# A change to a kernel

A Trainium2 kernel in raw Bass. Each change is traced through the code before it is run; then its result is given, and at the end why.

## The inputs

From the reference program:

~~~python
D_MODEL = 1024
BATCH = 1
SEQ = 512
DEPTH = 2
N_META = 16
BLOCK = 128
WINDOW = 128
ROPE_THETA = 10000.0
EPS = 1e-6
NEG = -1e30
SWA_HEADS = 8
SWA_KV_HEADS = 2
SWA_HEAD_DIM = 64
SWA_GROUP = SWA_HEADS // SWA_KV_HEADS
MLA_HEADS = 8
MLA_Q_RANK = 256
MLA_KV_RANK = 128
MLA_NOPE_DIM = 64
MLA_ROPE_DIM = 32
MLA_V_DIM = 64
MLA_QK_DIM = MLA_NOPE_DIM + MLA_ROPE_DIM
SWA_Q_W = SWA_HEADS * SWA_HEAD_DIM
SWA_KV_W = SWA_KV_HEADS * SWA_HEAD_DIM
MLA_OUT_W = MLA_HEADS * MLA_V_DIM
MIX_W = SWA_Q_W + MLA_OUT_W
IN_W = SWA_Q_W + 2 * SWA_KV_W + MLA_Q_RANK + MLA_KV_RANK + MLA_ROPE_DIM
D_FF = -(-8 * D_MODEL // (3 * 256)) * 256
kernel_name = "hymba_swa_sink_mla_hybrid"
_drawn_inputs = setup_inputs
def setup_inputs(seed: int = 0) -> dict:
    key = jax.random.key(seed)
    ks = jax.random.split(key, 20)
    f32 = jnp.float32
    nrm = lambda k, shape, scale: jax.random.normal(k, shape, f32) * scale
    gain = lambda k, shape: 1.0 + 0.02 * jax.random.normal(k, shape, f32)
    return {
        "x": nrm(ks[0], (BATCH, SEQ, D_MODEL), 1.0),
        "meta_tokens": nrm(ks[1], (N_META, D_MODEL), 1.0),
        "attn_norm": gain(ks[2], (DEPTH, D_MODEL)),
        "w_in": nrm(ks[3], (DEPTH, D_MODEL, IN_W), D_MODEL ** -0.5),
        "q_norm": gain(ks[4], (DEPTH, MLA_Q_RANK)),
        "w_q_up": nrm(ks[5], (DEPTH, MLA_Q_RANK, MLA_HEADS * MLA_QK_DIM), MLA_Q_RANK ** -0.5),
        "kv_norm": gain(ks[6], (DEPTH, MLA_KV_RANK)),
        "w_kv_up": nrm(ks[7], (DEPTH, MLA_KV_RANK, MLA_HEADS * (MLA_NOPE_DIM + MLA_V_DIM)),
                        MLA_KV_RANK ** -0.5),
        "sinks": nrm(ks[8], (DEPTH, SWA_HEADS), 1.0),
        "out_norm_swa": gain(ks[9], (DEPTH, SWA_Q_W)),
        "out_norm_mla": gain(ks[10], (DEPTH, MLA_OUT_W)),
        "w_o": nrm(ks[11], (DEPTH, MIX_W, D_MODEL), MIX_W ** -0.5),
        "ffn_norm": gain(ks[12], (DEPTH, D_MODEL)),
        "w_gate": nrm(ks[13], (DEPTH, D_MODEL, D_FF), D_MODEL ** -0.5),
        "w_up": nrm(ks[14], (DEPTH, D_MODEL, D_FF), D_MODEL ** -0.5),
        "w_down": nrm(ks[15], (DEPTH, D_FF, D_MODEL), D_FF ** -0.5),
        "final_norm": gain(ks[16], (D_MODEL,)),
    }
def setup_inputs(seed=0):
    import zlib
    import numpy as np
    out = dict(_drawn_inputs(seed))
    spreads = {}
    factors = {'q_norm': 5.653,
     'kv_norm': 2.779,
     'sinks': 3.827,
     'out_norm_swa': 3.731,
     'out_norm_mla': 3.743,
     'ffn_norm': 4.056,
     'final_norm': 2.84}
    for name, (base, spread) in spreads.items():
        noise = np.random.default_rng([zlib.crc32(name.encode()), seed]).standard_normal(out[name].shape)
        drawn = base * np.exp(spread * noise) if base else spread * noise
        out[name] = __import__('jax').numpy.asarray(drawn.astype(out[name].dtype))
    for name, factor in factors.items():
        out[name] = (out[name] * factor).astype(out[name].dtype)
    return out
~~~

## The kernel

This version passes the check below. Parts that the changes do not touch are left out, as marked.

~~~python
from contextlib import ExitStack
import numpy as np
import concourse.bass as bass
from concourse import mybir
F32 = mybir.dt.float32
F32R = mybir.dt.float32r
ALU = mybir.AluOpType
ACT = mybir.ActivationFunctionType
AX = mybir.AxisListType
P = 128
D_MODEL = 1024
DEPTH = 2
N_META = 16
SEQ = 512
T = N_META + SEQ
NB = SEQ // P
EPS = 1e-6
NEG = -1e30
HEADS = 8
SWA_DIM = 64
Q_RANK = 256
KV_RANK = 128
NOPE = 64
ROPE = 32
V_DIM = 64
SWA_SCALE = SWA_DIM ** -0.5
MLA_SCALE = (NOPE + ROPE) ** -0.5
D_FF = -(-8 * D_MODEL // (3 * 256)) * 256
KT = D_MODEL // P
FT = D_FF // P
UNIT = KT * P
CHUNK = T // 2
U_IN, U_KV, U_Q, U_O, U_GU, U_DOWN = 0, 10, 11, 13, 21, 21 + 2 * FT
DOWN_PARTS = (6, 6, 5, 5)
DOWN_AT = (0, 6, 12, 17)
UNITS = U_DOWN + KT * len(DOWN_PARTS)
RAW, SPLIT = 4, 2
O_UNITS = [(0, 0), (2, 0), (0, 1), (2, 1), (4, 0), (6, 0), (4, 1), (6, 1)]
S_RING, PT_BANK, O_BANK = 4, 5, 7
S_LONG = 512 - (T - P)
STAT_AT, ROOT_AT, MIX_AT = 42, 47, 49
META_AT, META_BANK = (1, 14), 4
PROJ = ["kva", "S1", "kr", "qa0", "qa1", "Skv", "KRS", "ka", "Sq", "q0", "q1", "q2", "q3", "va",
        "n0", "n1", "n2", "n3", "VA", "V0", "V1", "VM", "H0", "H1", "H2", "H3", "H4", "H5", "H6", "H7"]
ACT_DRAIN = ["n0", "n1", "n2", "n3"]
DRAIN = ["S1", "kva"] + [name for name in PROJ[2:] if name not in ACT_DRAIN]
UNIT_OF = {"kva": 0, "kr": 1, "qa0": 2, "qa1": 3, "ka": 4, "q0": 5, "q1": 6, "q2": 7, "q3": 8, "va": 9}
A_G = len(PROJ)
A_O = A_G + 2
A_F = A_O + KT
A_D = A_F + 2 * FT + 1
ACCS = A_D + KT
STAT_TILES = [KT, 1, 2, 4, 4, KT]
ST_ATTN, ST_KV, ST_Q, ST_SWA, ST_MLA, ST_FFN = range(6)
STATS = len(STAT_TILES)
C_ID, C_ONES, C_SEL, C_MASK, C_COS, C_SIN, C_TBL = 0, 128, 256, 320, 576, 576 + T, 576 + 2 * T
C_END = 576 + 3 * T
G_ATTN, G_FFN, G_Q, G_KV, G_SWA, G_MLA, G_SINK, G_LAYER = 0, 8, 16, 18, 19, 23, 27, 35
G_FINAL = DEPTH * G_LAYER
def build(nc, xT, consts, gains, w_in, w_kv, w_q, w_o, w_gate, w_up, w_down, out):
    ctx = ExitStack()
    with ctx:
        base = nc.sbuf_base
        at = [-(-base // 64) * 64]
        def place(name, shape, dt=F32, offset=None):
            size = 4 * int(np.prod(shape[1:]))
            if offset is None:
                offset = at[0]
                at[0] += -(-size // 32) * 32
            return nc.alloc_sbuf_tensor_at(name, shape, dt, offset=offset)
        def sem(name):
            return ctx.enter_context(nc.semaphore(name))
        h = place("h", [P, KT, T])
        u_hi = place("u_hi", [P, KT, T], F32R)
        u_lo = place("u_lo", [P, KT, T], F32R)
        raw = place("raw", [P, RAW, UNIT])
        w_hi = place("w_hi", [P, SPLIT, UNIT], F32R)
        w_lo = place("w_lo", [P, SPLIT, UNIT], F32R)
        x0 = at[0]
        act_hi = place("act_hi", [P, FT, T], F32R)
        act_lo = place("act_lo", [P, FT, T], F32R)
        x1 = at[0]
        at[0] = x0
        q_swa = place("q_swa", [P, 4, T])
        k_swa = place("k_swa", [P, T])
        v_swa = place("v_swa", [P, NB, P])
        v_swa_meta = place("v_swa_meta", [N_META, P])
        mix_at = at[0]
        q_mla = place("q_mla", [P, HEADS, T])
        k_mla = place("k_mla", [P, HEADS, T])
        mix_hi_a = place("mix_hi_a", [P, 4, T], F32R, offset=x0)
        mix_hi_b = place("mix_hi_b", [P, 4, T], F32R, offset=mix_at)
        mix_lo_b = place("mix_lo_b", [P, 4, T], F32R, offset=mix_at + 4 * KT * T)
        v_mla = place("v_mla", [P, NB, HEADS * V_DIM])
        v_mla_meta = place("v_mla_meta", [N_META, HEADS * V_DIM])
        soft_at = at[0]
        probs = place("probs", [P, S_RING, T + 1])
# ... lines 98 to 107 left out
        at[0] = max(at[0], x1)
# ... lines 109 to 121 left out
        rot_a = place("rot_a", [P, T])
        rot_b = place("rot_b", [P, T])
# ... lines 124 to 143 left out
        ps = ctx.enter_context(nc.psum_tensor("ps", [P, 8, 512], F32))
# ... lines 145 to 154 left out
        acc_ready = sem("acc_ready")
        drained = sem("drained")
# ... lines 157 to 159 left out
        sq_made = sem("sq_made")
        sq_added = sem("sq_added")
        var_ready = sem("var_ready")
        r_ready = sem("r_ready")
        tables_ready = sem("tables_ready")
        latent_ready = sem("latent_ready")
        ch_ready = sem("ch_ready")
        c_ready = sem("c_ready")
        swap_ready = sem("swap_ready")
        rot_step = sem("rot_step")
        krope_ready = sem("krope_ready")
        n_copied = sem("n_copied")
        s_ready = sem("s_ready")
        sink_put = sem("sink_put")
        max_ready = sem("max_ready")
        exp_ready = sem("exp_ready")
        inv_ready = sem("inv_ready")
        p_ready = sem("p_ready")
        pT_done = sem("pT_done")
        pT_copied = sem("pT_copied")
        pv_done = sem("pv_done")
        o_copied = sem("o_copied")
        m_pe = sem("m_pe")
        m_half = sem("m_half")
        m_dve = sem("m_dve")
        m_exp = sem("m_exp")
        mixf_ready = sem("mixf_ready")
        mixh_ready = sem("mixh_ready")
        mix_ready = sem("mix_ready")
        silu_done = sem("silu_done")
        prod_ready = sem("prod_ready")
        acth_ready = sem("acth_ready")
        act_ready = sem("act_ready")
        final_ready = sem("final_ready")
        stored = sem("stored")
        def unit0(L):
            return L * UNITS
        def acc0(L):
            return L * ACCS
        def stat(L, k):
            return L * STATS + k
        def made0(L, k):
            return L * sum(STAT_TILES) + sum(STAT_TILES[:k])
        def added0(L, k):
            return made0(L, k) + stat(L, k)
        def stat_acc(L, k):
            names = {ST_ATTN: "S1", ST_KV: "Skv", ST_Q: "Sq"}
            if L == DEPTH:
                return acc0(DEPTH)
            return acc0(L) + (PROJ.index(names[k]) if k in names else A_G + k - ST_SWA if k < ST_FFN else A_F + 1)
        def wait_sum_read(eng, L, k):
            if stat(L, k):
                eng.wait_ge(acc_ready, (stat_acc(L, k - 1) if k else stat_acc(L - 1, STATS - 1)) + 1)
        def wait_used(eng, n, it=0):
            L, r = divmod(n, UNITS)
            if r >= U_DOWN:
# ... lines 216 to 218 left out
                else:
                    eng.wait_ge(acc_ready, it + (acc0(L) + A_D + m + 1))
                return
            if r >= U_GU:
# ... lines 223 to 230 left out
            else:
                a = PROJ.index({U_KV: "VM", U_Q: "H3", U_Q + 1: "H7"}.get(r) or
                               next(k for k, u in UNIT_OF.items() if u == r))
            eng.wait_ge(acc_ready, it * 4 + (acc0(L) + a + 1))
        def first(L):
            return 0 if L < DEPTH - 1 else N_META
        def chunks(L):
            return [(0, CHUNK), (CHUNK, CHUNK)] if L < DEPTH - 1 else [(N_META, SEQ)]
        def acc_view(slot, L, lo=0, hi=P):
            if slot == "pT":
                return ps[lo:hi, PT_BANK:PT_BANK + 2, 0:CHUNK] if L < DEPTH - 1 else ps[lo:hi, PT_BANK, 0:SEQ]
            if L < DEPTH - 1:
                return ps[lo:hi, 2 * slot:2 * slot + 2, 0:CHUNK]
            return ps[lo:hi, 2 * slot, 0:SEQ]
        def tok_view(tile, L):
            if L < DEPTH - 1:
                return tile.rearrange("p (c n) -> p c n", c=2)
            return tile[:, N_META:T]
        def f32(ap):
            return ap.bitcast(F32)
        def drain_rank(name):
            return DRAIN.index(name) + 1
        def attn_blocks():
            for g in range(2):
                for p in range(4):
                    for half in range(2):
                        head = p + 4 * half if g == 0 else 2 * p + half
                        for b in range(NB):
                            yield g, head, b, p, half
        BLOCKS = list(attn_blocks())
        GB = len(BLOCKS) // 2
        def due(i, lag):
            return [x for x in (i - lag - 1, i - lag)
                    if 0 <= x < len(BLOCKS) and i == x + lag + (x < GB)]
        def key_range(g, b):
            diag = N_META + P * b
            if g == 0 and b:
                return diag - P, 2 * P, [b - 1, b], False
            return 0, diag + P, list(range(b + 1)), True
        def s_bank(g, b):
            return b if g == 0 else (4, 0, 1, 3)[b]
        def s_view(g, b, n):
            if g and b == NB - 1:
                return ps[:, 2:4, :].rearrange("p c n -> p (c n)")[:, S_LONG:S_LONG + n]
            return ps[:, s_bank(g, b), 0:n]
        def turned(U, x, w=1):
            g, _, b, _, _ = BLOCKS[U % len(BLOCKS)]
            if g and b == NB - 1:
                return ps[:, 4:6, :].rearrange("p c n -> p (c n)")[:, 512 - P + P * x:512 - P + P * (x + w)]
            return ps[:, PT_BANK + 1 - U % 2, P * x:P * (x + w)]
        def pieces(g, b):
            _, _, blocks, meta = key_range(g, b)
            return [0] * meta + [N_META * meta + P * x for x in range(len(blocks))]
        def mix_tile(part, t):
            if t < 4:
                return (mix_hi_a if part == "hi" else mix_lo_a)[:, t, :]
            return (mix_hi_b if part == "hi" else mix_lo_b)[:, t - 4, :]
        def mix_part(dve, L, t, f):
            dve.wait_ge(mixh_ready, L * KT + t + 1)
            dve.tensor_tensor(mix_tile("lo", t)[:, f:], oT[:, t, f:], f32(mix_tile("hi", t)[:, f:]), ALU.subtract)\
               .then_inc(mix_ready, 1)
        def ffn_u(dve, u_part, L, m, f):
            g = L * G_LAYER + G_FFN + m
            dve.wait_ge(drained, acc0(L) + A_O + m + 1)
            u_part(m, gn[:, g:g + 1], f, 2 * KT * L + KT + m)
        block = ctx.enter_context(nc.Block())
        @block.sync
        def _(sp):
            def load(n, src, width=UNIT, it=0):
                slot = n % RAW
                if n >= RAW:
                    sp.wait_ge(lo_ready, it * 4 + (n - RAW + 1))
                sp.dma_start(raw[:, slot, 0:width], src).then_inc(raw_landed[slot], 16)
# ... lines 304 to 335 left out
        def _(pool):
            def sums(L, k):
                f = 0 if k < ST_SWA else first(L)
                a0 = added0(L, k)
                wait_sum_read(pool, L, k)
                pool.memset(sq_sum[:, :], 0.0).then_inc(sq_added, 1)
                for j in range(STAT_TILES[k]):
                    pool.wait_ge(sq_made, made0(L, k) + j + 1)
                    pool.wait_ge(sq_added, a0 + j + 1)
                    src = first_sq[:, j, :] if L == 0 and k == ST_ATTN else sq[:, :]
                    pool.tensor_tensor(sq_sum[:, f:], sq_sum[:, f:], src[:, f:], ALU.add).then_inc(sq_added, 1)
            def product(f, L, par, step=0):
                pool.wait_ge(silu_done, step + (L * FT + f + 1))
                pool.wait_ge(drained, step * 2 + (acc0(L) + A_F + 2 * f + 3))
                t = first(L)
                pool.tensor_tensor(up[:, par, t:], gate[:, par, t:], up[:, par, t:], ALU.mult)\
                    .then_inc(prod_ready, 1)
            sums(0, ST_ATTN)
            for L in range(DEPTH):
                for k in (ST_KV, ST_Q, ST_SWA, ST_MLA, ST_FFN):
                    sums(L, k)
                with pool.Fori(0, FT // 2) as i:
                    for c in range(2):
                        product(c, L, c, step=i * 2)
                f = first(L)
                a0, m0 = added0(L + 1, 0), made0(L + 1, 0)
                wait_sum_read(pool, L + 1, 0)
                pool.memset(sq_sum[:, :], 0.0).then_inc(sq_added, 1)
                with pool.Fori(0, KT) as i:
                    pool.wait_ge(sq_made, i + m0 + 1)
                    pool.wait_ge(sq_added, i + a0 + 1)
                    pool.tensor_tensor(sq_sum[:, f:], sq_sum[:, f:], sq[:, f:], ALU.add).then_inc(sq_added, 1)
        @block.scalar
        def _(act):
            def hi(n, width=UNIT, it=0):
                act.wait_ge(raw_landed[n % RAW], it * 16 + 16 * (n // RAW + 1))
                if n >= SPLIT:
                    wait_used(act, n - SPLIT, it)
                act.activation(w_hi[:, n % SPLIT, 0:width], raw[:, n % RAW, 0:width], ACT.Copy)\
                   .then_inc(hi_ready, 1)
            def square(src, L, k, j, f=0, step=0):
                act.wait_ge(sq_added, step + (added0(L, k) + j + 1))
                if not isinstance(step, int):
                    act.nop(nofuse=True)
                act.activation(sq[:, f:], src, ACT.Square).then_inc(sq_made, 1)
            def gained(m, gain, f):
                act.activation(u_hi[:, m, f:], h[:, m, f:], ACT.Copy, scale=gain).then_inc(uh_ready, 1)
            def root(L, k, dst, f=0):
                act.wait_ge(var_ready, stat(L, k) + 1)
                act.activation(dst[:, f:], var[:, f:], ACT.Sqrt).then_inc(r_ready, 1)
            def latent_squares(L, j, k, jj):
                act.wait_ge(drained, acc0(L) + drain_rank(["kva", "qa0", "qa1"][j]))
                square(c_raw[:, j, :], L, k, jj)
            def latent_hi(L, j):
                act.wait_ge(latent_ready, 3 * L + j + 1)
                act.activation(c_hi[:, j, :], c_raw[:, j, :], ACT.Copy).then_inc(ch_ready, 1)
            def rotary_keys(L, j):
                act.wait_ge(drained, acc0(L) + drain_rank("KRS"))
                act.activation(k_mla[64:P, 2 * j:2 * j + 2, :], kr_sum.unsqueeze(1).broadcast_to([64, 2, T]),
                               ACT.Copy).then_inc(krope_ready, 1)
            def nope(L, j):
                a = PROJ.index(f"n{j}")
                act.wait_ge(acc_ready, acc0(L) + a + 1)
                s = a % 4
                for e in range(2):
                    ins = act.activation(k_mla[0:64, 2 * j + e, :].rearrange("p (c n) -> p c n", c=2),
                                         ps[64 * e:64 * e + 64, 2 * s:2 * s + 2, 0:CHUNK], ACT.Copy)
                ins.then_inc(n_copied, 1)
            def swap(L, name, scale, before):
                a = PROJ.index(name)
                s = a % 4
                act.wait_ge(acc_ready, acc0(L) + a + 1)
                if before:
                    act.wait_ge(drained, acc0(L) + drain_rank(before))
                for qd in range(4):
                    o = 32 * (qd ^ 1)
                    ins = act.activation(swapped[o:o + 32, :].rearrange("p (c n) -> p c n", c=2),
                                         ps[32 * qd:32 * qd + 32, 2 * s:2 * s + 2, 0:CHUNK],
                                         ACT.Copy, scale=scale)
                ins.then_inc(swap_ready, 1)
            def attention(L):
                u0, f = L * len(BLOCKS), first(L)
                def copy_pT(i):
                    g, _, b, _, _ = BLOCKS[i]
                    U = u0 + i
                    w = len(pieces(g, b))
                    act.wait_ge(pT_done, U + 1)
                    if U >= 2:
                        act.wait_ge(pv_done, U - 1)
                    act.activation(pT[:, U % 2, 0:w * P], turned(U, 0, w), ACT.Copy).then_inc(pT_copied, 1)
                def exponential(i):
                    g, _, b, _, _ = BLOCKS[i]
                    U = u0 + i
                    n = key_range(g, b)[1] + (1 if g == 0 else 0)
                    c = U % S_RING
                    act.wait_ge(max_ready, U + 1)
                    if U >= S_RING:
                        act.wait_ge(pT_done, U - S_RING + 1)
                    act.activation(probs[:, c, 0:n], s_view(g, b, n), ACT.Exp, bias=neg_max[:, c:c + 1],
                                   accum_out=row_sum[:, c:c + 1]).then_inc(exp_ready, 1)
                for i in range(len(BLOCKS) + 4):
                    for x in due(i, 3):
                        copy_pT(x)
                    if i < len(BLOCKS):
                        exponential(i)
                    for g in range(2 if L < DEPTH - 1 else 0):
                        if i == META_AT[g] + 2:
                            meta_exponential(L, g)
                    for x in due(i, 6):
                        if x % 8 == 7:
                            pair_squares(L, x // 8)
                    if i == ROOT_AT:
                        root(L, ST_SWA, r_kv, f)
                    if i >= MIX_AT + 1 and (i - MIX_AT - 1) % 2 == 0 and (i - MIX_AT - 1) // 2 < 4:
                        mix_part(L, (i - MIX_AT - 1) // 2)
                pair_squares(L, 7)
            def pair_squares(L, p):
                act.wait_ge(o_copied, L * 8 + p + 1)
                if p % 4 == 0 and L < DEPTH - 1:
                    act.wait_ge(m_dve, 20 * L + 10 * (p // 4 + 1))
                square(oT[:, p, first(L):], L, ST_SWA + p // 4, p % 4, first(L))
            def mix_part(L, t):
                f = first(L)
                act.wait_ge(mixf_ready, L * KT + t + 1)
                act.activation(mix_tile("hi", t)[:, f:], oT[:, t, f:], ACT.Copy).then_inc(mixh_ready, 1)
            def meta_exponential(L, g):
                w = N_META + (1 if g == 0 else 0)
                act.wait_ge(m_dve, 20 * L + 10 * g + 4)
                act.activation(ms[:, :, 0:w], ms[:, :, 0:w], ACT.Exp).then_inc(m_exp, 1)
# ... lines 465 to 477 left out
            for L in range(DEPTH):
# ... lines 479 to 523 left out
                def silu(p, step=0):
                    act.wait_ge(drained, step * 2 + (acc0(L) + A_F + 2 * p + 2))
                    act.activation(gate[:, p % 2, f:], gate[:, p % 2, f:], ACT.Silu).then_inc(silu_done, 1)
                def act_part(p, at_tile, step=0):
                    act.wait_ge(prod_ready, step + (L * FT + p + 1))
                    if not isinstance(at_tile, int):
                        act.nop(nofuse=True)
                    act.activation(act_hi[:, at_tile, f:], up[:, p % 2, f:], ACT.Copy).then_inc(acth_ready, 1)
# ... lines 532 to 544 left out
                act.activation(warm[:, :], ones[:, 0:1], ACT.Sqrt)
                def down(m, step=0, at_m=None, last=False):
                    at_m = m if at_m is None else at_m
                    for c in range(4):
# ... lines 549 to 554 left out
                        hi(n, P * DOWN_PARTS[(2 + c) % 4], it=step)
                    act.wait_ge(drained, step + (acc0(L) + A_D + m + 1))
                    if not isinstance(at_m, int):
                        act.nop(nofuse=True)
# ... lines 559 to 567 left out
        def _(dve):
            def lo(n, width=UNIT, it=0):
                dve.wait_ge(hi_ready, it * 4 + (n + 1))
                dve.tensor_tensor(w_lo[:, n % SPLIT, 0:width], raw[:, n % RAW, 0:width],
                                  f32(w_hi[:, n % SPLIT, 0:width]), ALU.subtract).then_inc(lo_ready, 1)
            def u_part(m, gain, f, n, step=0, at_m=None):
                at_m = m if at_m is None else at_m
                dve.wait_ge(uh_ready, step + (n + 1))
                dve.scalar_tensor_tensor(out=u_lo[:, at_m, f:], in0=h[:, at_m, f:], scalar=gain,
                                         in1=f32(u_hi[:, at_m, f:]), op0=ALU.mult, op1=ALU.subtract)\
                   .then_inc(u_ready, 1)
            def mean_square(L, k, a, slot, count, f_layer, rank=None, part=None):
                s = stat(L, k)
                v = tok_view(var[:, :], f_layer)
                if part:
                    q0 = first(f_layer) + (part - 1) * (T - first(f_layer)) // 4
                    q1 = first(f_layer) + part * (T - first(f_layer)) // 4
                    dve.wait_ge(drained, a + 1)
                    ins = dve.reciprocal(var[:, q0:q1], var[:, q0:q1])
                    if part == 4:
                        ins.then_inc(var_ready, 1)
                    return
                rank = a + 1 if rank is None else rank
                dve.wait_ge(acc_ready, a + 1)
                if s:
                    dve.wait_ge(r_ready, s)
                dve.tensor_scalar(v, acc_view(slot, f_layer), 1.0 / count, EPS, ALU.mult, ALU.add)\
                   .then_inc(drained, 1)
                if part == 0:
                    return
                dve.wait_ge(drained, rank)
                dve.reciprocal(v, v).then_inc(var_ready, 1)
            def two(ap):
                return ap.rearrange("p (c n) -> p c n", c=2)
            def proj_wait(L, name):
                a = PROJ.index(name)
                dve.wait_ge(acc_ready, acc0(L) + a + 1)
                return a % 4
            def bank(s, lo_=0, hi_=P):
                return ps[lo_:hi_, 2 * s:2 * s + 2, 0:CHUNK]
            def scaled(L, name, dst, table, lo_=0, hi_=P):
                s = proj_wait(L, name)
                return dve.tensor_tensor(two(dst), bank(s, lo_, hi_), two(table), ALU.mult)
            def rotate(L, name, dst, scale, j):
                s = proj_wait(L, name)
                dve.wait_ge(swap_ready, 5 * L + j + 1)
                if L or j:
                    dve.wait_ge(drained, acc0(L) + drain_rank(name) - 1)
                dve.scalar_tensor_tensor(out=two(rot_a[:, :]), in0=bank(s), scalar=scale,
                                         in1=two(cos_r[:, :]), op0=ALU.mult, op1=ALU.mult).then_inc(rot_step, 1)
                dve.tensor_tensor(rot_b[:, :], swapped[:, :], sin_r[:, :], ALU.mult).then_inc(rot_step, 1)
                dve.wait_ge(rot_step, 2 * (5 * L + j) + 2)
                dve.tensor_tensor(dst, rot_a[:, :], rot_b[:, :], ALU.add).then_inc(drained, 1)
            def latent(L, j):
                k = ST_KV if j == 0 else ST_Q
                g = gn[:, L * G_LAYER + (G_KV if j == 0 else G_Q + j - 1):][:, 0:1]
                dve.wait_ge(sq_made, made0(L, k) + max(j, 1))
                dve.wait_ge(r_ready, stat(L, k) + 1)
                dve.scalar_tensor_tensor(out=c_raw[:, j, :], in0=c_raw[:, j, :], scalar=g,
                                         in1=(r_kv if j == 0 else r_q)[:, :], op0=ALU.mult, op1=ALU.mult)\
                   .then_inc(latent_ready, 1)
            def latent_lo(L, j):
                dve.wait_ge(ch_ready, 3 * L + j + 1)
                dve.tensor_tensor(c_lo[:, j, :], c_raw[:, j, :], f32(c_hi[:, j, :]), ALU.subtract)\
                   .then_inc(c_ready, 1)
            def values(L, name, dst, dst_meta):
                s = proj_wait(L, name)
                dve.tensor_copy(dst, ps[:, 2 * s, :].rearrange("p (b n) -> p b n", b=NB))
                dve.tensor_copy(dst_meta, ps[0:N_META, 2 * s + 1, 0:P]).then_inc(drained, 1)
            def meta_masked(L, g):
# ... lines 638 to 644 left out
                scores = ps[0:N_META, META_BANK, 0:256].rearrange("p (h n) -> p h n", h=HEADS)[:, :, 0:N_META]
                dve.tensor_tensor(ms[:, :, 0:N_META], scores, mask, ALU.add).then_inc(m_dve, 1)
                dve.wait_ge(m_dve, n0 + 2)
                dve.tensor_reduce(mrow[:, 0, :], ms[:, :, 0:w], AX.X, ALU.max).then_inc(m_dve, 1)
# ... lines 649 to 652 left out
            def meta_probs(L, g):
                n0 = 20 * L + 10 * g
                w = N_META + (1 if g == 0 else 0)
                dve.wait_ge(m_exp, 2 * L + g + 1)
                dve.tensor_reduce(mrow[:, 1, :], ms[:, :, 0:w], AX.X, ALU.add).then_inc(m_dve, 1)
                dve.wait_ge(m_dve, n0 + 5)
                dve.reciprocal(mrow[:, 2, :], mrow[:, 1, :]).then_inc(m_dve, 1)
                dve.wait_ge(m_dve, n0 + 6)
                dve.tensor_tensor(ms[:, :, 0:N_META], ms[:, :, 0:N_META],
                                  mrow[:, 2, :].unsqueeze(2).broadcast_to([N_META, HEADS, N_META]),
                                  ALU.mult).then_inc(m_dve, 1)
            def meta_turned(L, g):
                dve.wait_ge(m_pe, 3 * (2 * L + g) + 2)
                dve.tensor_copy(mpT[:, :], ps[0:N_META, META_BANK, 256:256 + HEADS * N_META]).then_inc(m_dve, 1)
            def meta_out(L, g):
                dve.wait_ge(m_pe, 3 * (2 * L + g) + 3)
                dve.tensor_copy(oT[:, 4 * g:4 * g + 4, 0:N_META],
                                ps[:, META_BANK, 384:384 + 4 * N_META].rearrange("p (t n) -> p t n", t=4))\
                   .then_inc(m_dve, 2)
            def attention(L):
                u0, f = L * len(BLOCKS), first(L)
                def put_sink(i):
                    g, head, b, _, _ = BLOCKS[i]
                    n = key_range(g, b)[1]
                    col = L * G_LAYER + G_SINK + head
                    dve.wait_ge(s_ready, u0 + i + 1)
                    dve.tensor_copy(ps[:, b, n:n + 1], gn[:, col:col + 1]).then_inc(sink_put, 1)
                def row_max(i):
                    g, head, b, _, _ = BLOCKS[i]
                    U = u0 + i
# ... lines 683 to 692 left out
                def invert(i):
                    U = u0 + i
                    c = U % S_RING
                    dve.wait_ge(exp_ready, U + 1)
                    if U >= S_RING:
                        dve.wait_ge(p_ready, U - S_RING + 1)
                    dve.reciprocal(inv_sum[:, c:c + 1], row_sum[:, c:c + 1]).then_inc(inv_ready, 1)
                def normalise(i):
                    g, _, b, _, _ = BLOCKS[i]
                    U = u0 + i
                    c = U % S_RING
                    dve.wait_ge(inv_ready, U + 1)
                    cols = probs[:, c, 0:key_range(g, b)[1]]
                    dve.tensor_scalar(cols, cols, inv_sum[:, c:c + 1], None, ALU.mult).then_inc(p_ready, 1)
                def copy_o(p):
                    dve.wait_ge(pv_done, u0 + 8 * p + 8)
                    dve.tensor_copy(oT[:, p, N_META:], ps[:, O_BANK, :]).then_inc(o_copied, 1)
# ... lines 710 to 741 left out
            def mix_full(L, t):
                f, g = first(L), t // 4
                gain = gn[:, L * G_LAYER + G_SWA + t:][:, 0:1]
                if t % 4 == 0:
                    dve.wait_ge(r_ready, stat(L, ST_SWA + g) + 1)
                dve.scalar_tensor_tensor(out=oT[:, t, f:], in0=oT[:, t, f:], scalar=gain, in1=(r_kv, r_q)[g][:, f:],
                                         op0=ALU.mult, op1=ALU.mult).then_inc(mixf_ready, 1)
# ... lines 749 to 764 left out
            for L in range(DEPTH):
# ... lines 766 to 775 left out
                s = proj_wait(L, "kr")
                dve.tensor_tensor(two(kr_t[0:64, :]), bank(s, 0, 64), two(tbl_r[64:P, :]), ALU.mult)\
                   .then_inc(drained, 1)
                lo(n0 + 3)
                scaled(L, "qa0", c_raw[:, 1, :], r_main[:, :]).then_inc(drained, 1)
                lo(n0 + 4)
                scaled(L, "qa1", c_raw[:, 2, :], r_main[:, :]).then_inc(drained, 1)
                lo(n0 + 5)
                mean_square(L, ST_KV, a0 + PROJ.index("Skv"), PROJ.index("Skv") % 4, KV_RANK, 0)
                s = proj_wait(L, "KRS")
                dve.tensor_copy(two(kr_sum), bank(s, 64, P)).then_inc(drained, 1)
                lo(n0 + 6)
                rotate(L, "ka", k_swa[:, :], 1.0, 0)
                mean_square(L, ST_Q, a0 + PROJ.index("Sq"), PROJ.index("Sq") % 4, Q_RANK, 0)
                for j in range(4):
                    lo(n0 + 7 + j)
                    rotate(L, f"q{j}", q_swa[:, j, :], SWA_SCALE, j + 1)
                    if j == 0:
                        latent(L, 0)
                    if j == 1:
                        latent(L, 1)
                        latent(L, 2)
                    if j == 2:
                        for c in range(3):
                            latent_lo(L, c)
# ... lines 801 to 809 left out
                for j in range(HEADS):
# ... lines 811 to 813 left out
                    dve.scalar_tensor_tensor(out=two(q_mla[:, j, :]), in0=bank(s), scalar=MLA_SCALE, in1=two(tbl),
                                             op0=ALU.mult, op1=ALU.mult)\
                       .then_inc(drained, 1 if j < HEADS - 1 else 1 + len(ACT_DRAIN))
                    if j % 4 == 3:
                        lo(n0 + 13 + j // 4)
# ... lines 819 to 826 left out
                lo(n0 + U_O + 3)
                def add_h(a, slot, m, hn, step=0, at_m=None):
                    at_m = m if at_m is None else at_m
                    dve.wait_ge(acc_ready, step + (a + 1))
                    hv = tok_view(h[:, at_m, :], L)
                    dve.tensor_tensor(hv, hv, acc_view(slot, L), ALU.add).then_inc(drained, 1)
                for j, (m0, half) in enumerate(O_UNITS):
                    if 2 <= j < KT - 1:
# ... lines 835 to 841 left out
                lo(n0 + U_O + KT + 1)
                def scale_acc(a, slot, dst, step=0):
                    dve.wait_ge(acc_ready, step + (a + 1))
                    dve.tensor_tensor(tok_view(dst, L), acc_view(slot, L), tok_view(r_main[:, :], L), ALU.mult)\
                       .then_inc(drained, 1)
                def act_part(p, tile, step=0):
                    dve.wait_ge(acth_ready, step + (L * FT + p + 1))
                    dve.tensor_tensor(act_lo[:, tile, f:], up[:, p % 2, f:], f32(act_hi[:, tile, f:]),
                                      ALU.subtract).then_inc(act_ready, 1)
# ... lines 851 to 873 left out
                def down(m, step=0, it=None, last=False):
                    for c in range(4):
                        n = n0 + U_DOWN + 4 * m + 2 + c
                        if last and c >= 2:
                            if L < DEPTH - 1:
                                lo(n)
                            continue
                        lo(n, P * DOWN_PARTS[(2 + c) % 4], it=step)
                    add_h(a2 + m, 1 + m % 2, m, 0, step=step, at_m=None if it is None else it)
                def next_u(m, step=0, at_m=None):
                    if L < DEPTH - 1:
                        gbase = gl + G_LAYER + G_ATTN
                        gain = gn[:, gbase + m:gbase + m + 1] if at_m is None else \
                            gn[:, bass.ds(at_m + gbase, 1)]
                        dve.wait_ge(drained, step + (a2 + m + 1))
                        u_part(m, gain, 0, u0 + m, step=step, at_m=at_m)
# ... lines 890 to 907 left out
        def _(pe):
            def split_products(outs, n, tiles, rhs, begin, end):
                for x, (j, k, m_cols) in enumerate(tiles):
                    wh = w_hi[:, n % SPLIT, j:j + m_cols]
                    wl = w_lo[:, n % SPLIT, j:j + m_cols]
                    for y, (w, r) in enumerate(((wh, rhs[0]), (wh, rhs[1]), (wl, rhs[0]))):
                        for o, (c, cn) in outs:
                            mm = pe.matmul(o, w, (r(k) if callable(r) else r[:, k, :])[:, c:c + cn], start=begin and x == 0 and y == 0,
                                           stop=end and x == len(tiles) - 1 and y == 2)
                return mm
            def acc_outs(slot, L, m_cols=P):
                if slot == "pT":
                    return [(ps[:, PT_BANK + c, 0:cn], (k, cn)) for c, (k, cn) in enumerate(chunks(L))]
                return [(ps[0:m_cols, 2 * slot + c, 0:cn], (k, cn)) for c, (k, cn) in enumerate(chunks(L))]
            def ones_product(slot, L, f):
                for o, (c, cn) in acc_outs(slot, L):
                    mm = pe.matmul(o, ones, sq_sum[:, c:c + cn], start=True, stop=True)
                return mm
            def statistics(L, k, slot, f_layer):
                pe.wait_ge(sq_added, added0(L, k) + STAT_TILES[k] + 1 if k or L < DEPTH else
                           added0(DEPTH, 0) + KT + 1)
                ones_product(slot, f_layer, 0).then_inc(acc_ready, 1)
            def project(L):
                n0, a0 = unit0(L), acc0(L)
                for a, name in enumerate(PROJ):
# ... lines 933 to 938 left out
                    if name in UNIT_OF:
# ... lines 940 to 943 left out
                        for k in range(KT):
# ... lines 945 to 948 left out
                            mm = split_products(outs, n, [(k * P, k, cols)], (u_hi, u_lo), k == 0, k == KT - 1)
                        mm.then_inc(acc_ready, 1)
                    elif name in ("S1", "Skv", "Sq"):
                        if a == 1 and L == 0:
                            pe.wait_ge(consts_landed, 32)
                        statistics(L, {"S1": ST_ATTN, "Skv": ST_KV, "Sq": ST_Q}[name], slot, 0)
                    elif name == "KRS":
                        pe.wait_ge(drained, a0 + drain_rank("kr"))
                        for c in range(2):
                            mm = pe.matmul(ps[64:P, 2 * slot + c, 0:CHUNK], sel,
                                           kr_t[0:64, c * CHUNK:(c + 1) * CHUNK], start=True, stop=True)
                        mm.then_inc(acc_ready, 1)
                    elif name == "VA":
                        pe.wait_ge(drained, a0 + drain_rank("va"))
# ... lines 963 to 965 left out
                        pe.transpose(ps[0:N_META, 2 * slot + 1, 0:P], vT_swa[:, 0:N_META], ident)\
                          .then_inc(acc_ready, 1)
                    elif name[0] == "V":
                        wide = slice(HEADS * NOPE, HEADS * (NOPE + V_DIM))
# ... lines 970 to 972 left out
                        for c, t0, tn in blocks:
                            for y, (lat, w) in enumerate(((c_hi, w_hi), (c_hi, w_lo), (c_lo, w_hi))):
                                mm = pe.matmul(ps[0:tn, 2 * slot + c, :], lat[:, 0, t0:t0 + tn],
                                               w[:, n % SPLIT, wide], start=y == 0, stop=y == 2)
                        mm.then_inc(acc_ready, 1)
                    elif name[0] == "n":
                        j = int(name[1])
# ... lines 980 to 983 left out
                        mm = split_products(acc_outs(slot, 0), n, [(j * P, 0, P)], (c_hi, c_lo), True, True)
                        mm.then_inc(acc_ready, 1)
                    else:
                        j = int(name[1])
                        n = n0 + U_Q + j // 4
                        if j % 4 == 0:
                            pe.wait_ge(lo_ready, n + 1)
                        at_ = (j % 4) * 2 * P
                        mm = split_products(acc_outs(slot, 0), n, [(at_, 1, P), (at_ + P, 2, P)],
                                            (c_hi, c_lo), True, True)
                        mm.then_inc(acc_ready, 1)
            def q_rows(g, head, c0, cn):
                if g == 0:
                    r = 64 * (head // 4)
                    return q_swa[r:r + 64, head % 4, c0:c0 + cn]
                return q_mla[:, head, c0:c0 + cn]
            def k_rows(g, head, c0, cn):
                if g == 0:
                    r = 64 * (head // 4)
                    return k_swa[r:r + 64, c0:c0 + cn]
                return k_mla[:, head, c0:c0 + cn]
            def v_rows(g, head, b):
                c = 64 * (head // 4) if g == 0 else 64 * head
                if b is None:
                    return (v_swa_meta if g == 0 else v_mla_meta)[:, c:c + 64]
                return (v_swa if g == 0 else v_mla)[:, b, c:c + 64]
            def meta_scores(L, g):
                if g:
                    pe.wait_ge(m_dve, 20 * L + 10)
                for head in range(HEADS):
                    mm = pe.matmul(ps[0:N_META, META_BANK, 32 * head:32 * head + N_META],
                                   q_rows(g, head, 0, N_META), k_rows(g, head, 0, N_META), start=True, stop=True)
                    if g == 0 and head == HEADS // 2 - 1:
                        mm.then_inc(m_half, 1)
                        pe.wait_ge(m_half, L + 1)
                mm.then_inc(m_pe, 1)
            def meta_turn(L, g):
                pe.wait_ge(m_dve, 20 * L + 10 * g + 7)
                for head in range(HEADS):
                    c = 256 + N_META * head
                    mm = pe.transpose(ps[0:N_META, META_BANK, c:c + N_META], ms[:, head, 0:N_META],
                                      cst[0:N_META, C_ID:C_ID + N_META])
                mm.then_inc(m_pe, 1)
            def meta_outputs(L, g):
                pe.wait_ge(m_dve, 20 * L + 10 * g + 8)
                for head in range(HEADS):
                    p, half = (head % 4, head // 4) if g == 0 else (head // 2, head % 2)
                    c = 384 + N_META * p
                    mm = pe.matmul(ps[64 * half:64 * half + 64, META_BANK, c:c + N_META],
                                   v_rows(g, head, None), mpT[:, N_META * head:N_META * head + N_META],
                                   start=True, stop=True)
                mm.then_inc(m_pe, 1)
            def attention(L):
                u0 = L * len(BLOCKS)
                def scores(i):
                    g, head, b, _, _ = BLOCKS[i]
                    U = u0 + i
# ... lines 1041 to 1060 left out
                def turn(i):
                    g, _, b, _, _ = BLOCKS[i]
                    U = u0 + i
                    pe.wait_ge(p_ready, U + 1)
                    if i >= 2:
                        pe.wait_ge(pT_copied, U - 1)
                    if g and b == NB - 1 and i < len(BLOCKS) - 1:
                        pe.wait_ge(exp_ready, U + 2)
                    for x, c in enumerate(pieces(g, b)):
                        mm = pe.transpose(turned(U, x), probs[:, U % S_RING, c:c + P], ident)
                    mm.then_inc(pT_done, 1)
                def outputs(i):
                    g, head, b, p, half = BLOCKS[i]
                    U = u0 + i
# ... lines 1075 to 1082 left out
                    for x, kb in enumerate(blocks):
                        mm = pe.matmul(o, v_rows(g, head, kb), pT[:, U % 2, c0 + P * x:c0 + P * x + P],
                                       start=x == 0 and not meta, stop=x == len(blocks) - 1)
                    mm.then_inc(pv_done, 1)
                scores(0)
                scores(1)
                for i in range(len(BLOCKS) + 4):
# ... lines 1090 to 1097 left out
                        for step, work in ((0, meta_scores), (4, meta_turn), (7, meta_outputs)):
                            if i == META_AT[g] + step:
                                work(L, g)
                    if i == STAT_AT:
                        pe.wait_ge(pT_copied, u0 + STAT_AT - 1)
                        statistics(L, ST_SWA, "pT", L)
                        pe.wait_ge(drained, acc0(L) + A_G + 1)
            for L in range(DEPTH):
                n0, a0 = unit0(L), acc0(L)
                project(L)
                pe.wait_ge(drained, a0 + A_G)
                pe.wait_ge(masks_ready, 2)
                pe.wait_ge(krope_ready, 4 * (L + 1))
                attention(L)
                def unit(n, slot, tiles, rhs, begin, end, step=0):
                    pe.wait_ge(lo_ready, step + (n + 1))
                    split_products(acc_outs(slot, L), n, tiles, rhs, begin, end)\
                        .then_inc(acc_ready if end else unit_used, 1)
                whole = [(k * P, k, P) for k in range(KT)]
                mix = (lambda t: mix_tile("hi", t), lambda t: mix_tile("lo", t))
                pe.wait_ge(mix_ready, L * KT + 4)
                for j, (m0, half) in enumerate(O_UNITS):
                    n = n0 + U_O + j
                    pe.wait_ge(lo_ready, n + 1)
                    for k in range(4):
                        if half:
                            pe.wait_ge(mix_ready, L * KT + 4 + k + 1)
                        for m in (m0, m0 + 1):
# ... lines 1126 to 1132 left out
                            if half and k == 3:
                                mm.then_inc(acc_ready, 1)
                    if not half:
                        mm.then_inc(o_half_used, 1)
                    if j == 0:
                        statistics(L, ST_MLA, "pT", L)
                        pe.wait_ge(drained, a0 + A_G + 2)
                a1 = a0 + A_F
                for j, i_acc in enumerate((0, 2, 3, 4)):
                    if i_acc < 4:
                        pe.wait_ge(drained, a0 + A_O + 4 + i_acc + 1)
                    if j == 0:
                        pe.wait_ge(lo_ready, n0 + U_GU + 1)
                        for k in range(KT):
                            pe.wait_ge(u_ready, 2 * KT * L + KT + k + 1)
                            mm = split_products(acc_outs(0, L), n0 + U_GU, [whole[k]], (u_hi, u_lo), k == 0,
                                                k == KT - 1)
                        mm.then_inc(acc_ready, 1)
                        pe.wait_ge(drained, a0 + A_O + 4 + 2)
                        statistics(L, ST_FFN, 1, L)
# ... lines 1153 to 1171 left out
    def angles(d):
        inv = np.float32(10000.0) ** (-np.arange(0, d, 2, dtype=np.float32) / np.float32(d))
        return inv.astype(np.float32)[:, None] * pos[None, :]
# ... lines 1175 to 1199 left out
def _tiles(w, k_tiles):
    L, K, M = w.shape
    return w.reshape(L, k_tiles, P, M // P, P).transpose(0, 3, 2, 1, 4)
def _o_units(w):
    units = [w[:, m:m + 2, :, 4 * half:4 * half + 4].transpose(0, 2, 1, 3, 4).reshape(DEPTH, P, UNIT)
             for m, half in O_UNITS]
    return np.stack(units, axis=1)
def _columns(g):
    return g.reshape(-1, P).T
def kernel(x, meta_tokens, attn_norm, w_in, q_norm, w_q_up, kv_norm, w_kv_up, sinks,
# ... lines 1210 to 1238 left out
    args = [nc.dram_tensor(k, a.shape, mybir.dt.from_np(a.dtype), kind="ExternalInput").ap()
            for k, a in arrays.items()]
    args.append(nc.dram_tensor("out_t", (KT, P, SEQ), F32, kind="ExternalOutput").ap())
# ... lines 1242 to 1245 left out
~~~

## The check

Each version is built for the chip and then run in the instruction-level simulator with its race detector on. The run must end, and the outputs must be finite and agree with the reference within bounds. A version can fail by a data race, a semaphore race, a deadlock, NaN or inf, wrong values, a read of memory that it has not written, or a refusal by the build. The simulator fills memory that was never written with NaN and refuses most reads of bytes that still belong to an earlier tile.

## Change 1, to the kernel above

~~~diff
--- before.py
+++ after.py
@@ -82,7 +82,7 @@
         x1 = at[0]
         at[0] = x0
         q_swa = place("q_swa", [P, 4, T])
-        k_swa = place("k_swa", [P, T])
+        k_swa = place("k_swa", [P, 2, T])
         v_swa = place("v_swa", [P, NB, P])
         v_swa_meta = place("v_swa_meta", [N_META, P])
         mix_at = at[0]
@@ -169,6 +169,7 @@
         rot_step = sem("rot_step")
         krope_ready = sem("krope_ready")
         n_copied = sem("n_copied")
+        keys_padded = sem("keys_padded")
         s_ready = sem("s_ready")
         sink_put = sem("sink_put")
         max_ready = sem("max_ready")
@@ -180,7 +181,6 @@
         pv_done = sem("pv_done")
         o_copied = sem("o_copied")
         m_pe = sem("m_pe")
-        m_half = sem("m_half")
         m_dve = sem("m_dve")
         m_exp = sem("m_exp")
         mixf_ready = sem("mixf_ready")
@@ -352,6 +352,13 @@
                     .then_inc(prod_ready, 1)
             sums(0, ST_ATTN)
             for L in range(DEPTH):
+                if L:
+                    pool.wait_ge(acc_ready, acc0(L))
+                pool.wait_ge(sq_added, added0(L, ST_KV))
+                pool.memset(k_swa[64:P, 0, :], 0.0).then_inc(keys_padded, 1)
+                pool.wait_ge(keys_padded, 2 * L + 1)
+                pool.memset(k_swa[0:64, 1, :], 0.0).then_inc(keys_padded, 1)
+                pool.wait_ge(keys_padded, 2 * L + 2)
                 for k in (ST_KV, ST_Q, ST_SWA, ST_MLA, ST_FFN):
                     sums(L, k)
                 with pool.Fori(0, FT // 2) as i:
@@ -617,7 +624,12 @@
                                          in1=two(cos_r[:, :]), op0=ALU.mult, op1=ALU.mult).then_inc(rot_step, 1)
                 dve.tensor_tensor(rot_b[:, :], swapped[:, :], sin_r[:, :], ALU.mult).then_inc(rot_step, 1)
                 dve.wait_ge(rot_step, 2 * (5 * L + j) + 2)
-                dve.tensor_tensor(dst, rot_a[:, :], rot_b[:, :], ALU.add).then_inc(drained, 1)
+                if name == "ka":
+                    dve.tensor_tensor(k_swa[0:64, 0, :], rot_a[0:64, :], rot_b[0:64, :], ALU.add)
+                    dve.tensor_tensor(k_swa[64:P, 1, :], rot_a[64:P, :], rot_b[64:P, :], ALU.add)\
+                       .then_inc(drained, 1)
+                else:
+                    dve.tensor_tensor(dst, rot_a[:, :], rot_b[:, :], ALU.add).then_inc(drained, 1)
             def latent(L, j):
                 k = ST_KV if j == 0 else ST_Q
                 g = gn[:, L * G_LAYER + (G_KV if j == 0 else G_Q + j - 1):][:, 0:1]
@@ -785,7 +797,7 @@
                 s = proj_wait(L, "KRS")
                 dve.tensor_copy(two(kr_sum), bank(s, 64, P)).then_inc(drained, 1)
                 lo(n0 + 6)
-                rotate(L, "ka", k_swa[:, :], 1.0, 0)
+                rotate(L, "ka", None, 1.0, 0)
                 mean_square(L, ST_Q, a0 + PROJ.index("Sq"), PROJ.index("Sq") % 4, Q_RANK, 0)
                 for j in range(4):
                     lo(n0 + 7 + j)
@@ -994,13 +1006,11 @@
                         mm.then_inc(acc_ready, 1)
             def q_rows(g, head, c0, cn):
                 if g == 0:
-                    r = 64 * (head // 4)
-                    return q_swa[r:r + 64, head % 4, c0:c0 + cn]
+                    return q_swa[:, head % 4, c0:c0 + cn]
                 return q_mla[:, head, c0:c0 + cn]
             def k_rows(g, head, c0, cn):
                 if g == 0:
-                    r = 64 * (head // 4)
-                    return k_swa[r:r + 64, c0:c0 + cn]
+                    return k_swa[:, head // 4, c0:c0 + cn]
                 return k_mla[:, head, c0:c0 + cn]
             def v_rows(g, head, b):
                 c = 64 * (head // 4) if g == 0 else 64 * head
@@ -1013,9 +1023,6 @@
                 for head in range(HEADS):
                     mm = pe.matmul(ps[0:N_META, META_BANK, 32 * head:32 * head + N_META],
                                    q_rows(g, head, 0, N_META), k_rows(g, head, 0, N_META), start=True, stop=True)
-                    if g == 0 and head == HEADS // 2 - 1:
-                        mm.then_inc(m_half, 1)
-                        pe.wait_ge(m_half, L + 1)
                 mm.then_inc(m_pe, 1)
             def meta_turn(L, g):
                 pe.wait_ge(m_dve, 20 * L + 10 * g + 7)
@@ -1107,6 +1114,7 @@
                 project(L)
                 pe.wait_ge(drained, a0 + A_G)
                 pe.wait_ge(masks_ready, 2)
+                pe.wait_ge(keys_padded, 2 * L + 2)
                 pe.wait_ge(krope_ready, 4 * (L + 1))
                 attention(L)
                 def unit(n, slot, tiles, rhs, begin, end, step=0):
~~~

### Trace

1. The diff, hunk by hunk.
- `k_swa` becomes `[P, 2, T]`. It grows by 4·528 = 2112 bytes, and `mix_at` moves with it.
- Semaphore `keys_padded` is added and `m_half` is removed.
- Pool gains, per layer, a wait on `acc_ready` (L = 1 only), a wait on `sq_added`, two memsets of half slots of `k_swa`, and waits on its own `keys_padded`.
- `rotate` for `"ka"` writes two half-partition adds in place of one. The other names keep their add.
- The call becomes `rotate(L, "ka", None, 1.0, 0)`.
- `q_rows` and `k_rows` for g = 0 return 128 partitions. Slot `head // 4` selects the keys.
- `meta_scores` loses its increment and wait on `m_half` in bank 4.
- PE waits for `keys_padded` at `2 * L + 2` before `attention(L)`.

2. Layout. Is any overlay broken by the shift? `q_swa` takes 4·528·4 = 8448 bytes from `x0`, and `mix_hi_a` is the same size at `x0`, so it ends where `k_swa` starts. `mix_at` is read from `at[0]` after `v_swa_meta`, so it moves with the layout. `mix_hi_b` (8448 bytes) lies in `q_mla` (16896 bytes). `mix_lo_b` sits at `mix_at + 4 * KT * T` = `mix_at` + 16896, the start of `k_mla`. These relations hold. `mix_lo_a` and the tiles in the unprinted placement lines cannot be checked.

3. Space. FT = 22, so `act_hi` and `act_lo` take 2·46464 = 92928 bytes from `x0` to `x1`. The printed attention tiles through `probs` now take 8448 + 4224 + 2048 + 512 + 16896 + 16896 + 8192 + 2048 + 8464 = 67728 bytes. `at[0] = max(at[0], x1)` absorbs the growth if the unprinted tiles end below `x1`; otherwise the total grows by at most 2112 bytes. The full total cannot be formed, so a small doubt stays.

4. Who fills each byte of `k_swa`? Pool writes `[64:P, 0, :]` and `[0:64, 1, :]`. Vector writes `[0:64, 0, :]` and `[64:P, 1, :]`. The four pieces cover 128 partitions × 2 × 528 with no overlap, so Pool and Vector need no order between their new writes. PE sees the Vector halves through `pe.wait_ge(drained, a0 + A_G)` and the Pool halves through `keys_padded` ≥ 2 (L = 0) and ≥ 4 (L = 1). No byte is left unwritten.

5. Do the Pool memsets meet older data at L = 0? The only early tile in sight that may share this region is `first_sq`, whose placement is unprinted. `sums(0, ST_ATTN)` makes one memset and eight adds, so `sq_added` reaches 9. `added0(0, ST_KV)` = 8 + 1 = 9. The wait therefore covers completion of every add that reads `first_sq`, and those adds waited on `sq_made` for the writes. That alias would be safe even if it exists.

6. The same at L = 1. Slots 0 and 1 of `k_swa` begin at `x0` + 8448 and + 10560, exactly tiles 4 and 5 of `act_hi`. Layer 0's down products read them. `acc0(1)` = `ACCS`, which counts every accumulation of layer 0, the eight down accumulations included, and PE issues those in order. Vector's `act_part` also reads `act_hi`, but its `act_ready` precedes the product in the intended chain; the line where PE waits for it is unprinted. The pads then follow the last PE read of `act_hi` and also layer 0's attention reads of `k_swa`. `added0(1, ST_KV)` = 27 + 8 + 6 + 1 = 42. The count is 33 for layer 0, plus 9 from the memset and the `Fori` of 8, giving 42. The constant is right.

7. And the overwrite in the other direction: can layer 0's `act_hi` write pass the pad? ACT's write waits for `prod_ready`, which Pool increments in `product`, after Pool itself has waited for `keys_padded` at 2L + 2. Ordered.

8. Deadlock through the new Pool waits? At L = 1 Pool has already run the `Fori` over eight `sq_made`. The squares follow the residual additions of the down accumulations, so `acc_ready` at `acc0(1)` needs nothing that Pool has still to do. The next statistic, S1 of layer 1, needs `sq_added` 42, already given. Then come the memsets, with `keys_padded` 3 and 4, each awaited only after its own memset. PE's wait for 4 comes after Skv and Sq, which Pool serves later in its stream, and nothing in `sums` waits for the attention of the same layer before the pads. No cycle. All increments of `keys_padded` come from Pool, serialised by its waits, so each threshold is met by one set of increments only.

9. The split add. Only the second instruction increments `drained`. Is the first complete by then? The Trainium skill's page on PSUM says the VectorE queue is strict FIFO, and its page on VectorE says a next op does not start until the pipeline is empty, but warns that this does not make a same-engine read-after-write safe. No Vector instruction here reads `k_swa`; the consumer is PE. PE waits for `drained` at `a0 + A_G`, and after `ka` come Sq, q0 to q3 and many more drained Vector instructions, some with waits on `drained` counts. `drained` receives one increment for `ka`, as earlier, so `drain_rank` remains true.

10. Inputs of the split add. `wait_ge(rot_step, 2 * (5 * L + j) + 2)` covers `rot_a` and `rot_b` for both halves: 2 at L = 0, 12 at L = 1. Reuse of `rot_a` in `q0` waits for `drained` at the rank of Sq, which comes after both halves. Start partitions are 0 and 0, then 64 and 64, so neither instruction has two SBUF inputs in different quadrants, the hang shape. `dst=None` is touched only in the `else` branch. Pool's memsets address SBUF, never PSUM, and start at partitions 64 and 0.

11. Values. For head 2, lhsT is `q_swa[:, 2, …]`: rows 0–63 are head 2, rows 64–127 head 6. rhs is slot 0: keys of KV head 0 above, zeros below. The sum is head 2's score plus 0 × finite. For head 6, `head // 4` = 1: zeros in rows 0–63, KV head 1 in rows 64–127. Head 7 uses q tile 3 and slot 1. `rotate` fills all 128 rows and all T columns of each q tile, so the zero rows meet no NaN. `k_swa[:, head // 4, c0:c0 + cn]` is a two-dimensional operand on 128 partitions, legal for PE.

12. The removed `m_half`. Earlier, heads 0–3 used row strips from 0 and heads 4–7 from 64, both writing bank 4, and the Trainium skill's page on PSUM says two TensorE writes from different row tiles into one bank collide. Now all eight g = 0 products use K = 128, one row tile, and matmuls complete in program order. The reason for the wait is gone. `m_pe` still gets one increment per call, so the counts 3·(2L + g) + 2 and + 3 stay true. The body of `scores` is unprinted. If it obtains operands from `q_rows` and `k_rows`, it gets the same full-array form.

13. New PE read against later writes to `q_swa`. The full-row read now touches the other head's rows. `mix_hi_a` overwrites q tile 0 only after `mixf_ready`, which follows `r_ready` of ST_SWA, whose statistic needs all g = 0 outputs. At i = 50 the g = 0 scores (blocks 0–31) are long finished. Closed.

14. Weighing. No fault was found in the counts, coverage or values. The riskiest new access is Pool's pad at L = 1 over `act_hi` tiles 4 and 5, closed by `pool.wait_ge(acc_ready, acc0(L))`. What remains open is the unprinted placements and the SBUF total. The forecast is that the version passes.

Verdict before the run: it passes the check (chance of passing: 85 in 100).

### Result

The version passed the check.

## Why change 1 passed

A near version failed with a data race:

~~~text
RaceCondition: Serialization hazard (Pool instruction with Q7 core 4 writing SBUF partitions 64-79 then Pool instruction with Q7 core 0 writing SBUF partitions 64-79): the earlier instruction is Pool instruction #14 and engine Pool is only synchronized with Pool instructions through #13 when the current instruction issues; two Q7 cores both reading, or both writing, the same 16 SBUF partitions at the same time can corrupt data and hang the Pool engine (seen on trn2 hardware). Make the Pool engine wait for the earlier instruction's completion before it issues the current one.
Earlier instruction:
[cut]
~~~

From that version to this one:

~~~diff
--- before.py
+++ after.py
@@ -355,6 +355,9 @@
                 if L:
                     pool.wait_ge(acc_ready, acc0(L))
-                pool.memset(k_swa[64:P, 0, :], 0.0)
+                pool.wait_ge(sq_added, added0(L, ST_KV))
+                pool.memset(k_swa[64:P, 0, :], 0.0).then_inc(keys_padded, 1)
+                pool.wait_ge(keys_padded, 2 * L + 1)
                 pool.memset(k_swa[0:64, 1, :], 0.0).then_inc(keys_padded, 1)
+                pool.wait_ge(keys_padded, 2 * L + 2)
                 for k in (ST_KV, ST_Q, ST_SWA, ST_MLA, ST_FFN):
                     sums(L, k)
@@ -1112,5 +1115,5 @@
                 pe.wait_ge(drained, a0 + A_G)
                 pe.wait_ge(masks_ready, 2)
-                pe.wait_ge(keys_padded, L + 1)
+                pe.wait_ge(keys_padded, 2 * L + 2)
                 pe.wait_ge(krope_ready, 4 * (L + 1))
                 attention(L)
~~~

The riskiest place is the Pool order around `pool.memset(k_swa[64:P, 0, :], 0.0)`. Cores are counted from the operand's start partition, so this memset gives partitions 64-79 to core 0, while a Pool instruction starting at 0 gives them to core 4. The message states the deciding rule: two Q7 cores must not both write the same 16 partitions unordered. The GPSIMD page adds that consecutive Pool instructions are no barrier between cores.

In the near version the message shows core 4, then core 0, with Pool synchronised only through #13. The pair is likely the last add into `sq_sum` in `sums(0, ST_ATTN)` and this memset; the instruction names are cut. Inside `sums`, a `sq_added` wait precedes each add but none follows the last. `pool.wait_ge(sq_added, added0(L, ST_KV))` supplies it: 9 in layer 0, 42 in layer 1.

The reverse order, the half-partition memset followed by the `sq_sum` memset from partition 0, is held by the `keys_padded` waits at `2 * L + 1` and `2 * L + 2`. The near version lacked them; that second pair was not run to a message. The PE wait became `2 * L + 2` because each layer now makes two increments. In the kernel before the change every printed Pool operand starts at partition 0, so each core kept its own partitions.

On a chip. No chip run of this version is shown, and a pass in the simulator leaves that open.

The trace in hindsight. The forecast was right. Steps 5 and 6 decided it in effect, recounting the `sq_added` wait as 9 and 42, both correct, but as protection for an alias with `first_sq` or as a check of the constant. No step named the Q7 core shift; step 10 noted that the memsets "start at partitions 64 and 0" and stopped there, and step 14 ranked the `act_hi` overlay as riskiest instead. The pass settles the SBUF total and unprinted placements that steps 2, 3 and 14 left open, for the build and simulator. Steps 6 and 12 leaned on left-out lines, the PE wait for `act_ready` and the body of `scores`.

To carry over. When a Pool instruction is added whose operand starts at a partition other than its neighbours' start, map each one's Q7 cores from its own start partition, and check that Pool waits for the earlier instruction's completion both before and after it.
